# A change to a kernel

A Trainium2 kernel in Tile. Each change is traced through the code before it is run; then its result is given, and at the end why.

## The inputs

From the reference program:

~~~python
D_MODEL = 1024
BATCH = 1
SEQ = 1024
DEPTH = 1
PLE_DIM = 256
LRU_WIDTH = D_MODEL
LRU_BLOCKS = 8
LRU_BLOCK = LRU_WIDTH // LRU_BLOCKS
CONV_WIDTH = 4
LRU_C = 8.0
GLA_HEADS = 4
GLA_DK = D_MODEL // 2 // GLA_HEADS
GLA_DV = D_MODEL // GLA_HEADS
GLA_GATE_RANK = 16
GLA_TAU = 16.0
GLA_CHUNK = 64
PEER_HEADS = 8
PEER_KEYS = 128
PEER_EXPERTS = PEER_KEYS * PEER_KEYS
PEER_TOPK = 16
PEER_QDIM = 128
PEER_HALF = PEER_QDIM // 2
PEER_TOKEN_BLOCK = 128
DN_ALPHA = (2.0 * DEPTH) ** 0.25
DN_BETA = (8.0 * DEPTH) ** -0.25
LN_EPS = 1e-5
RMS_EPS = 1e-6
IN_SPLITS = (LRU_WIDTH, LRU_WIDTH, GLA_HEADS * GLA_DK, GLA_HEADS * GLA_DK,
             GLA_HEADS * GLA_DV, GLA_HEADS * GLA_DV, GLA_GATE_RANK, D_MODEL, D_MODEL)
IN_WIDTH = sum(IN_SPLITS)
kernel_name = "hawk_gla_peer_deepnorm_hybrid"
_first_inputs = setup_inputs
~~~

The reference program's inputs, by name, type and shape:

~~~text
x: float32 [1, 1024, 1024]
p: float32 [1, 1, 1024, 256]
w_in: float32 [1, 1024, 7184]
conv_w: float32 [1, 4, 1024]
conv_b: float32 [1, 1024]
lru_wr: float32 [1, 8, 128, 128]
lru_br: float32 [1, 8, 128]
lru_wi: float32 [1, 8, 128, 128]
lru_bi: float32 [1, 8, 128]
lru_lambda: float32 [1, 1024]
gla_wf2: float32 [1, 16, 512]
gla_bf: float32 [1, 512]
gla_norm_g: float32 [1, 1024]
w_out: float32 [1, 1024, 1024]
ln1_g: float32 [1, 1024]
ln1_b: float32 [1, 1024]
peer_wq: float32 [1, 1024, 1024]
peer_subkeys: float32 [1, 8, 2, 128, 64]
peer_u: float32 [1, 16384, 1024]
peer_v: float32 [1, 16384, 1024]
ple_gate_w: float32 [1, 1024, 1024]
ple_proj_w: float32 [1, 256, 1024]
ln2_g: float32 [1, 1024]
ln2_b: float32 [1, 1024]
~~~

## The kernel

This version passes the check below. Parts that the changes do not touch are left out, as marked.

~~~python
from contextlib import ExitStack
import concourse.bass as bass
import concourse.tile as tile
from concourse import mybir
from concourse.masks import make_identity
from concourse._compat import with_exitstack
F32 = mybir.dt.float32
F32R = mybir.dt.float32r
BF16 = mybir.dt.bfloat16
I32 = mybir.dt.int32
U32 = mybir.dt.uint32
AF = mybir.ActivationFunctionType
ALU = mybir.AluOpType
AX = mybir.AxisListType
PSUM = bass.MemoryType.PSUM
P = 128
T = 1024
D = 1024
KD = D // P
HT = 512
UT = 256
NH = T // HT
TT = HT // P
HEADS = 8
TOPK = 16
NSEL = HEADS * TOPK
KEYS = 128
ALPHA = 2.0 ** 0.25
LN_EPS = 1e-5
RMS_EPS = 1e-6
# ... lines 31 to 36 stand in the diff
    nc = tc.nc
# ... lines 38 to 59 stand in the diff
    make_identity(nc, ident)
    ones = mconst.tile([P, 1], F32, name="ones")
    nc.vector.memset(ones, 1.0)
    zeros_bf = mconst.tile([P, P], BF16, name="zeros_bf")
# ... lines 64 to 68 left out
    conv_w = load("conv_w", a["conv_w"], [P, 8, 4])
    conv_b = load("conv_b", a["conv_b"], [P, 8])
# ... lines 71 to 73 left out
    gla_bf = load("gla_bf", a["gla_bf"], [P, 4])
# ... lines 75 to 77 left out
    subk = load("subkeys", a["subkeys"], [P, HEADS, KEYS])
    nc.vector.tensor_scalar(gla_g, gla_g, 0.5, None, op0=ALU.mult)
    def row_bcast(t, src):
        nc.sync.dma_start(t, bass.AP(tensor=src.tensor, offset=src.offset, ap=[[0, P], [1, D]]))
# ... lines 82 to 88 stand in the diff
    j32i = mconst.tile([P, 1], I32, name="j32i")
    nc.vector.tensor_single_scalar(j32i, jcol, 31, op=ALU.bitwise_and)
    irow = mconst.tile([P, 32], I32, name="irow")
# ... lines 92 to 115 left out
    c4 = mconst.tile([P, 8], F32, name="c4")
# ... lines 117 to 120 left out
    nc.scalar.activation(e0, e0, AF.Exp, scale=-1.0)
# ... lines 122 to 126 left out
    for n in (15, 13, 11, 9, 7, 5, 3, 1):
        nc.vector.tensor_mul(e2, e2, e1)
        nc.vector.tensor_scalar(e2, e2, 1.0 / n, None, op0=ALU.add)
    nc.vector.scalar_tensor_tensor(e2, e2, 2.0, e0, op0=ALU.mult, op1=ALU.mult)
# ... lines 131 to 140 stand in the diff
    def mm3(o, wh, wl, xh, xl, first, last):
        nc.tensor.matmul(o, wh, xh, start=first, stop=False)
        nc.tensor.matmul(o, wh, xl, start=False, stop=False)
        nc.tensor.matmul(o, wl, xh, start=False, stop=last)
    def weights(src, name, shape):
        raw = wpool.tile(shape, F32, name=f"raw_{name}", tag="wraw")
        nc.sync.dma_start(raw, src)
        h = wpool.tile(shape, F32R, name=f"wh_{name}", tag="wh")
        l = wpool.tile(shape, F32R, name=f"wl_{name}", tag="wl")
        split(h, l, raw)
        return h, l
    def matT(src, X, name):
        wh, wl = weights(src, name, [P, KD, P])
# ... lines 154 to 160 stand in the diff
        kk = kd // n
        W = [weights(src[:, j * kk:(j + 1) * kk], name, [P, kk, 256]) for j in range(n)]
        for c in range(TT):
# ... lines 164 to 172 stand in the diff
    nc.vector.memset(h_last, 0.0)
    S = []
    for h in range(4):
        s_t = mconst.tile([P, 256], F32, name=f"S{h}")
        nc.vector.memset(s_t, 0.0)
        S.append(s_t)
    def lru_block(hf, n, X, m):
        zx = lru.tile([P, 3 + HT], F32, name="zx")
# ... lines 181 to 225 stand in the diff
        split(wh, wl, wfl)
        o = pz("pfl")
        for k in range(KD):
            mm3(o[:16], wh[:, k], wl[:, k], X[0][:, k], X[1][:, k], k == 0, k == KD - 1)
        fl = gla.tile([16, HT], F32, name="fl")
        nc.scalar.activation(fl, o[:16], AF.Copy)
        return fl
    def gla_head(hf, h, X, fl, m):
        o = pz("pf")
        nc.tensor.matmul(o, wf2[:, h * P:(h + 1) * P], fl, start=True, stop=True)
# ... lines 236 to 249 stand in the diff
        o = matT(a["w_z"][20 + h], X, "zk")
        k_ = gla.tile([P, HT], F32, name="k_")
        nc.scalar.activation(k_, o, AF.Copy)
# ... lines 253 to 266 stand in the diff
        pb = pz("pb")
        for c in range(TT):
            nc.tensor.matmul(pb[:, c * P:(c + 1) * P], rn[:, c:c + 1].to_broadcast([P, P]), ident, start=True, stop=True)
# ... lines 270 to 275 stand in the diff
            tr = gla.tile([P, HT], F32, name="tr")
            nc.scalar.activation(tr, o, AF.Tanh, scale=0.5)
            nc.vector.scalar_tensor_tensor(tr, tr, 1.0, o, op0=ALU.add, op1=ALU.mult)
            nc.vector.tensor_mul(oT[:, e], oT[:, e], tr)
            o = matT(a["w_z"][48 + n], X, "gb")
            tb = gla.tile([P, HT], F32, name="tb", tag="tr")
# ... lines 282 to 309 stand in the diff
            else:
                nc.vector.tensor_mul(Qv[:, :, 0, :], Qv[:, :, 0, :], Pv[:, :, 1, s - 1:s].to_broadcast([P, nb, s]))
            nc.vector.tensor_mul(Pv[:, :, 1, :], Pv[:, :, 1, :], Pv[:, :, 0, s - 1:s].to_broadcast([P, nb, s]))
# ... lines 313 to 323 stand in the diff
            nc.tensor.matmul(A[0:64, 64:128], ks[64][:, c, :], qs[64][:, c, :], start=False, stop=False,
                             skip_group_check=True)
            for b in range(2):
                nc.tensor.matmul(A[64 * b:64 * b + 32, 64 * b + 32:64 * b + 64], ks[32][:, 2 * c + b, :],
                                 qs[32][:, 2 * c + b, :], start=False, stop=b == 1, skip_group_check=True)
            for n, s in enumerate((16, 8, 4, 2, 1, 0)):
                kk = ks[s] if s else k_
                qq = qs[s] if s else q
                for b in range(4):
                    bs = slice(c * P + 32 * b, c * P + 32 * b + 32)
                    nc.tensor.matmul(B[32 * b:32 * b + 32, n, :], kk[:, bs], qq[:, bs], start=True, stop=True,
                                     skip_group_check=True)
            Bm = gla.tile([P, 6, 32], F32, name="Bm")
            nc.vector.tensor_mul(Bm, B, lmask)
            Dg = gla.tile([P, 32], F32, name="Dg")
            nc.vector.tensor_reduce(Dg, Bm.rearrange("p l i -> p i l"), axis=AX.X, op=ALU.add)
            AT = gla.tile([P, 4, 32], F32, name="AT", bufs=2)
# ... lines 341 to 363 stand in the diff
        return h, l
    def mixer(hf):
        X = act_split("x")
        for k in range(KD):
            raw = wpool.tile([P, HT], F32, name="xraw", tag="wraw")
            nc.sync.dma_start(raw, a["xT"][:, k, hf * HT:(hf + 1) * HT])
            split(X[0][:, k], X[1][:, k], raw)
# ... lines 371 to 379 stand in the diff
    def layer_norm(y, o, g, b, w):
        st = small.tile([P, 2, 6], F32, name=f"st{w}")
        for j in range(2):
# ... lines 383 to 385 left out
        rs = small.tile([P, 1], F32, name=f"rs{w}")
        nc.scalar.activation(rs, mv[:, 1:2], AF.Sqrt, bias=eps_l)
        nc.vector.reciprocal(rs, rs)
# ... lines 389 to 395 stand in the diff
            nc.vector.scalar_tensor_tensor(M[1][:, k], m[:, k], 0.5, M[0][:, k], op0=ALU.mult, op1=ALU.subtract)
        y = gla.tile([P, TT, D], F32, name="y", tag="m")
        for c in range(TT):
            t0 = hf * HT + c * P
            nc.sync.dma_start(y[:, c], a["x"][t0:t0 + P])
        for j in range(4):
# ... lines 402 to 408 stand in the diff
        for c in range(TT):
            layer_norm(y[:, c], y[:, c], ln1_g, ln1_b, 1)
            nc.sync.dma_start(x1_d[hf * TT + c], y[:, c])
            for k4 in range(2):
                o = pz("pt")
                for k in range(4):
                    kk = 4 * k4 + k
# ... lines 416 to 420 left out
        for h in range(HEADS):
# ... lines 422 to 424 left out
            sc = gla.tile([P, TT, 256], F32, name="sc_st", tag="v")
            o = [pz(f"psc{hp}") for hp in range(2)]
            for c in range(TT):
                ts = slice(c * P, (c + 1) * P)
                for hp in range(2):
                    pp = slice(64 * hp, 64 * hp + 64)
                    nc.tensor.matmul(o[hp][:, ts], qh[pp, ts], subk[pp, h], start=True, stop=True)
            for hp in range(2):
# ... lines 433 to 528 stand in the diff
        for s in range(NSEL):
            ug = gath.tile([P, D], F32, name="ug", tag="rows")
# ... lines 531 to 562 stand in the diff
        bt = gath.tile([P, D], F32, name="bt", tag="rows")
        nc.sync.dma_start(bt, base_d[ti])
        for e in range(2):
            es = slice(e * 512, (e + 1) * 512)
# ... lines 567 to 597 stand in the diff
                nc.sync.dma_start(raw, src)
                h = d_p.tile(shape, F32R, name=f"{name}h")
                l = d_p.tile(shape, F32R, name=f"{name}l")
                split(h, l, raw)
                return h, l
            def load_g(g):
                G = []
# ... lines 605 to 609 left out
            def hidden(g, i, G):
                o = hps.tile([P, HT], F32, name="ph", tag="h")
# ... lines 612 to 617 left out
                for q in range(2):
                    wq = w[:, 256 * q:256 * q + 256].rearrange("p (b t) -> p b t", t=16)
                    nc.vector.tensor_mul(wq, wq, G[q][:, :, i])
# ... lines 621 to 626 stand in the diff
                o = [vps.tile([P, 512], F32, name=f"pv{c}", tag="v") for c in range(TT)]
                for i in range(8):
                    r = (8 * g + i) * P
                    vh, vl = split_d(a["peer_v"][r:r + P, es], "v", [P, 512])
# ... lines 631 to 636 stand in the diff
                    else:
                        nc.vector.tensor_add(acc[c][:, es], acc[c][:, es], o[c])
            G = load_g(0)
            W = [hidden(0, i, G) for i in range(8)]
            for g in range(NG):
                value(g, W, 0)
                Wn = []
                if g + 1 < NG:
                    G = load_g(g + 1)
                    Wn += [hidden(g + 1, i, G) for i in range(RING - 8)]
                value(g, W, 1)
# ... lines 648 to 665 stand in the diff
    def cols(w, n):
        k = w.shape[0] // P
# ... lines 668 to 674 left out
    o["w_flow"] = c(w[:, 5120:5136].reshape(KD, P, 16).transpose(1, 0, 2))
    o["conv_w"] = c(g["conv_w"][0].reshape(4, 8, P).transpose(2, 1, 0))
    for n in ("conv_b", "lru_br", "lru_bi", "lru_lambda", "gla_norm_g"):
# ... lines 678 to 685 stand in the diff
    o["ple_proj_w"] = cols(g["ple_proj_w"][0], 4)
    o["peer_wq"] = cols(g["peer_wq"][0], 8)
# ... lines 688 to 711 left out
~~~

## The check

Each version is built for the chip and then run in the instruction-level simulator with its race detector on. The run must end, and the outputs must be finite and agree with the reference within bounds. A version can fail by a data race, a semaphore race, a deadlock, NaN or inf, wrong values, a read of memory that it has not written, or a refusal by the build. The simulator fills memory that was never written with NaN and refuses most reads of bytes that still belong to an earlier tile. Tile gives a tile its slot at its first write; tiles of one tag take their slots in the order in which the code first writes them, while other ready work may be reordered; a deadlock over slots is found when the kernel is built. The race detector takes semaphore waits and drains, with what follows from them, as order. Queue order serves between TensorE's matmuls and transposes, except in the row-tile case below; on another engine it does not order a compute instruction's write after an earlier compute instruction's read, whatever the distance. It also counts as data races, when nothing orders them, two engines on one PSUM bank and 32-partition quadrant, reads included; two matmuls from different row tiles of one tiling mode into one bank and quadrant; and two Pool instructions in which different Q7 cores both read or both write the same 16 partitions, the cores being counted from each operand's start partition. A wait on an engine's compute instruction covers its earlier compute instructions. Most reads of SBUF or PSUM bytes last written under another tensor's name are refused, padding included.

## Change 1, to the kernel above

~~~diff
--- before.py
+++ after.py
@@ -31,6 +31,11 @@
 NEG = -3.0e38
 ROWS = 6
 RING = 10
+RATE = (0.8, 0.8, 0.8, 0.65)
+GT = (0, 1, 6, 7)
+DT = (4, 5, 2, 3)
+DT_AT = ((2,), (3,), (), (), ())
+ORDER = "GABGAGAGBGAGBGBGG"
 LEVELS = (1, 2, 4, 8, 16, 32, 64)
 @with_exitstack
 def kernel_body(ctx: ExitStack, tc: tile.TileContext, a: dict, out: bass.AP, tap=None):
@@ -38,22 +43,25 @@
     const = ctx.enter_context(tc.tile_pool(name="const", bufs=1))
     acts = ctx.enter_context(tc.tile_pool(name="acts", bufs=1))
     peer = ctx.enter_context(tc.tile_pool(name="peer", bufs=1))
-    keep = ctx.enter_context(tc.tile_pool(name="keep", bufs=4))
+    keep = ctx.enter_context(tc.tile_pool(name="keep", bufs=3))
+    rt = ctx.enter_context(tc.tile_pool(name="rt", bufs=1))
     small = ctx.enter_context(tc.tile_pool(name="small", bufs=2))
     gath = ctx.enter_context(tc.tile_pool(name="gath", bufs=ROWS))
     ps_f = ctx.enter_context(tc.tile_pool(name="ps_f", bufs=1, space=PSUM))
     dram = ctx.enter_context(tc.tile_pool(name="dram", bufs=1, space=bass.MemoryType.DRAM))
     mctx = ctx.enter_context(ExitStack())
+    gla = mctx.enter_context(tc.tile_pool(name="gla", bufs=1))
+    wpool = mctx.enter_context(tc.tile_pool(name="wpool", bufs=2))
     mconst = mctx.enter_context(tc.tile_pool(name="mconst", bufs=1))
-    wpool = mctx.enter_context(tc.tile_pool(name="wpool", bufs=2))
-    lru = mctx.enter_context(tc.tile_pool(name="lru", bufs=1))
-    gla = mctx.enter_context(tc.tile_pool(name="gla", bufs=1))
-    rt = mctx.enter_context(tc.tile_pool(name="rt", bufs=1))
     ps = mctx.enter_context(tc.tile_pool(name="ps", bufs=1, space=PSUM))
+    lctx = mctx.enter_context(ExitStack())
+    lru = lctx.enter_context(tc.tile_pool(name="lru", bufs=2))
+    psg = lctx.enter_context(tc.tile_pool(name="psg", bufs=1, space=PSUM))
     x1_d = dram.tile([T // P, P, D], F32, name="x1_d")
     base_d = dram.tile([T // P, P, D], F32, name="base_d")
     g_d = dram.tile([KEYS // 8, P, HT // 16, 8, 16], F32, name="g_d")
     sc_d = dram.tile([T // P, P, HEADS, 2 * KEYS], F32, name="sc_d")
+    xs_d = dram.tile([2, P, KD, HT // 2], F32, name="xs_d")
     def pz(name):
         return ps.tile([P, 512], F32, name=name, tag="pz", bufs=3)
     ident = const.tile([P, P], F32, name="ident")
@@ -82,7 +90,7 @@
         return t
     iota128 = const.tile([P, P], F32, name="iota128")
     nc.gpsimd.iota(iota128, pattern=[[1, P]], base=0, channel_multiplier=0, allow_small_or_imprecise_dtypes=True)
-    iota16 = mconst.tile([P, TOPK], F32, name="iota16")
+    iota16 = const.tile([P, TOPK], F32, name="iota16")
     nc.gpsimd.iota(iota16, pattern=[[1, TOPK]], base=0, channel_multiplier=0, allow_small_or_imprecise_dtypes=True)
     jcol = mconst.tile([P, 1], I32, name="jcol")
     nc.gpsimd.iota(jcol, pattern=[[0, 1]], base=0, channel_multiplier=1)
@@ -131,10 +139,36 @@
     nc.vector.tensor_scalar(c4, lam, -1.0, 0.0, op0=ALU.mult, op1=ALU.max)
     nc.vector.tensor_add(c4, c4, e2)
     nc.vector.tensor_scalar(c4, c4, 4.0, None, op0=ALU.mult)
+    nz = mconst.tile([P, 8], F32, name="nz")
+    nc.vector.tensor_scalar(nz, c4, -2.0, None, op0=ALU.mult)
+    half = mconst.tile([P, 1], F32, name="half")
+    nc.vector.memset(half, 0.5)
+    minus1 = mconst.tile([P, 1], F32, name="minus1")
+    nc.vector.memset(minus1, -1.0)
+    ngla_bf = mconst.tile([P, 4], F32, name="ngla_bf")
+    nc.vector.tensor_scalar(ngla_bf, gla_bf, -1.0, None, op0=ALU.mult)
+    QS, KS = {}, {}
+    for lv in (1, 2, 4, 8, 16):
+        QS[lv] = mconst.tile([P, UT], F32, name=f"qs{lv}")
+        nc.gpsimd.memset(QS[lv], 0.0)
+        if lv > 1:
+            KS[lv] = mconst.tile([P, UT], F32, name=f"ks{lv}")
+            nc.gpsimd.memset(KS[lv], 0.0)
     eps_r = mconst.tile([P, 1], F32, name="eps_r")
     nc.vector.memset(eps_r, RMS_EPS)
     eps_l = const.tile([P, 1], F32, name="eps_l")
     nc.vector.memset(eps_l, LN_EPS)
+    flow = {"it": None, "credit": 0.0, "rate": 0.0, "routing": False}
+    def pump(t):
+        if flow["it"] is None:
+            return
+        flow["credit"] += t * flow["rate"]
+        while flow["credit"] > 0:
+            try:
+                flow["credit"] -= next(flow["it"])
+            except StopIteration:
+                flow["it"] = None
+                return
     def split(h, l, src):
         nc.scalar.activation(h, src, AF.Copy)
         nc.vector.tensor_tensor(l, src, h, op=ALU.subtract)
@@ -154,7 +188,10 @@
         o = pz(f"p{name}")
         for k in range(KD):
             mm3(o, wh[:, k], wl[:, k], X[0][:, k], X[1][:, k], k == 0, k == KD - 1)
+        pump(5.2)
         return o
+    def rows(X):
+        return [[x[:, k] for k in range(KD)] for x in X]
     def mat(src, X, name, kd, done):
         o = [pz(f"p{name}{c}").rearrange("p (c e) -> p c e", c=2) for c in range(TT // 2)]
         n = max(kd // 4, 1)
@@ -164,9 +201,10 @@
             ts = slice(c * P, (c + 1) * P)
             for k in range(kd):
                 wh, wl = W[k // kk]
-                mm3(o[c // 2][:, c % 2], X[0][:, k, ts], X[1][:, k, ts], wh[:, k % kk], wl[:, k % kk],
+                mm3(o[c // 2][:, c % 2], X[0][k][:, ts], X[1][k][:, ts], wh[:, k % kk], wl[:, k % kk],
                     k == 0, k == kd - 1)
             done(c, o[c // 2][:, c % 2])
+            pump(0.33 * kd)
     conv_tail = mconst.tile([P, 8, 3], F32, name="conv_tail")
     nc.vector.memset(conv_tail, 0.0)
     h_last = mconst.tile([P, 8], F32, name="h_last")
@@ -181,45 +219,50 @@
         nc.vector.tensor_copy(zx[:, :3], conv_tail[:, n])
         o = matT(a["w_z"][n], X, "zx")
         nc.scalar.activation(zx[:, 3:], o, AF.Copy)
+        ua = lru.tile([P, HT], F32, name="ua")
+        nc.scalar.activation(ua, o, AF.Identity, bias=conv_b[:, n:n + 1], scale=conv_w[:, n, 3:4])
         if hf + 1 < NH:
             nc.vector.tensor_copy(conv_tail[:, n], zx[:, HT:HT + 3])
-        wr = lru.tile([P, P], F32, name="wr", bufs=2)
-        wi = lru.tile([P, P], F32, name="wi", bufs=2)
-        nc.sync.dma_start(wr, a["lru_wr"][n])
-        nc.sync.dma_start(wi, a["lru_wi"][n])
-        ua = lru.tile([P, HT], F32, name="ua")
-        nc.vector.tensor_scalar(ua, zx[:, 3:], conv_w[:, n, 3:4], conv_b[:, n:n + 1], op0=ALU.mult, op1=ALU.add)
+        wri = lru.tile([P, 2, P], F32, name="wri")
+        nc.sync.dma_start(wri, a["lru_wri"][n])
         for j in (2, 1, 0):
             nc.vector.scalar_tensor_tensor(ua, zx[:, j:j + HT], conv_w[:, n, j:j + 1], ua, op0=ALU.mult, op1=ALU.add)
+        yield
         pr = pz("pr")
-        nc.tensor.matmul(pr, wr, ua, start=True, stop=True)
+        nc.tensor.matmul(pr, wri[:, 0], ua, start=True, stop=True)
         pi = pz("pi")
-        nc.tensor.matmul(pi, wi, ua, start=True, stop=True)
+        nc.tensor.matmul(pi, wri[:, 1], ua, start=True, stop=True)
+        pump(1.7)
         r = lru.tile([P, HT], F32, name="r")
         nc.scalar.activation(r, pr, AF.Sigmoid, bias=lru_br[:, n:n + 1])
         iu = lru.tile([P, HT], F32, name="iu")
         nc.scalar.activation(iu, pi, AF.Sigmoid, bias=lru_bi[:, n:n + 1])
         nc.vector.tensor_mul(iu, iu, ua)
+        c0 = lru.tile([P, HT], F32, name="c0", tag="gy")
+        nc.scalar.activation(c0, r, AF.Exp, scale=nz[:, n:n + 1])
         nc.scalar.activation(r, r, AF.Tanh, scale=c4[:, n:n + 1])
+        nc.scalar.activation(c0, c0, AF.Identity, bias=half, scale=0.5)
         c = lru.tile([P, HT], F32, name="c")
-        nc.vector.tensor_scalar(c, r, 1.0, None, op0=ALU.add)
-        nc.vector.reciprocal(c, c)
+        nc.vector.scalar_tensor_tensor(c, r, 1.0, c0, op0=ALU.add, op1=ALU.mult)
+        nc.vector.scalar_tensor_tensor(c, c, 2.0, c0, op0=ALU.subtract, op1=ALU.mult)
         nc.scalar.activation(r, r, AF.Sqrt)
-        nc.vector.scalar_tensor_tensor(iu, iu, 2.0, c, op0=ALU.mult, op1=ALU.mult)
+        nc.vector.scalar_tensor_tensor(iu, iu, -2.0, c, op0=ALU.mult, op1=ALU.mult)
         nc.vector.tensor_mul(iu, iu, r)
-        nc.vector.tensor_scalar(c, c, 2.0, -1.0, op0=ALU.mult, op1=ALU.add)
-        h = lru.tile([P, HT], F32, name="h")
-        nc.vector.tensor_tensor_scan(h, c, iu, h_last[:, n:n + 1], op0=ALU.mult, op1=ALU.add)
+        nc.scalar.activation(c, c, AF.Identity, bias=minus1, scale=-2.0)
+        nc.vector.tensor_tensor_scan(iu, c, iu, h_last[:, n:n + 1], op0=ALU.mult, op1=ALU.add)
         if hf + 1 < NH:
-            nc.vector.tensor_copy(h_last[:, n:n + 1], h[:, HT - 1:HT])
+            nc.vector.tensor_copy(h_last[:, n:n + 1], iu[:, HT - 1:HT])
+        yield
         o = matT(a["w_z"][8 + n], X, "zy")
         gy = lru.tile([P, HT], F32, name="gy")
         nc.scalar.activation(gy, o, AF.Gelu)
-        nc.vector.tensor_mul(h, h, gy)
+        nc.vector.tensor_mul(iu, iu, gy)
+        yield
         o = matT(a["w_z"][40 + n], X, "ga")
         tg = lru.tile([P, HT], F32, name="tg", tag="gy")
         nc.scalar.activation(tg, o, AF.Tanh, scale=0.5)
-        nc.vector.scalar_tensor_tensor(m[:, n], tg, 1.0, h, op0=ALU.add, op1=ALU.mult)
+        nc.vector.scalar_tensor_tensor(m[:, n], tg, 1.0, iu, op0=ALU.add, op1=ALU.mult)
+        yield
     def gla_flow(X):
         wh = gla.tile([P, KD, 16], F32R, name="wfh")
         wl = gla.tile([P, KD, 16], F32R, name="wfl_")
@@ -236,14 +279,17 @@
         al = gla.tile([P, HT], F32, name="al")
         ab = gla.tile([P, HT], F32, name="ab")
         nc.scalar.activation(ab, o, AF.Abs, bias=gla_bf[:, h:h + 1])
-        nc.vector.tensor_scalar(al, o, gla_bf[:, h:h + 1], 0.0, op0=ALU.add, op1=ALU.min)
+        nc.scalar.activation(al, o, AF.Relu, bias=ngla_bf[:, h:h + 1], scale=-1.0)
         nc.scalar.activation(ab, ab, AF.Exp, scale=-1.0)
         nc.scalar.activation(ab, ab, AF.Ln, bias=1.0)
-        nc.vector.tensor_sub(al, al, ab)
-        nc.scalar.activation(al, al, AF.Tanh, scale=1.0 / 32.0)
-        nc.vector.tensor_scalar(al, al, -1.0, 1.0, op0=ALU.mult, op1=ALU.add)
-        nc.vector.reciprocal(al, al)
-        nc.vector.tensor_scalar(al, al, 2.0, -1.0, op0=ALU.mult, op1=ALU.add)
+        nc.vector.tensor_add(al, al, ab)
+        c0 = gla.tile([P, HT], F32, name="c0", tag="tr")
+        nc.scalar.activation(c0, al, AF.Exp, scale=-1.0 / 16.0)
+        nc.scalar.activation(al, al, AF.Tanh, scale=-1.0 / 32.0)
+        nc.scalar.activation(c0, c0, AF.Identity, bias=half, scale=0.5)
+        nc.vector.scalar_tensor_tensor(al, al, 1.0, c0, op0=ALU.subtract, op1=ALU.mult)
+        nc.vector.scalar_tensor_tensor(al, al, 2.0, c0, op0=ALU.add, op1=ALU.mult)
+        nc.scalar.activation(al, al, AF.Identity, bias=minus1, scale=2.0)
         o = matT(a["w_z"][16 + h], X, "zq")
         q_ = gla.tile([P, HT], F32, name="q_")
         nc.scalar.activation(q_, o, AF.Copy, scale=128.0 ** -0.5)
@@ -253,14 +299,21 @@
         v = gla.tile([P, TT, 256], F32, name="v")
         def v_done(c, o):
             nc.scalar.activation(v[:, c], o, AF.Copy)
-        mat(a["w_v"][h], X, "zv", KD, v_done)
+        mat(a["w_v"][h], rows(X), "zv", KD, v_done)
+        yield
         oT = gla.tile([P, 2, HT], F32, name="oT")
-        pn = pz("pn")
         for u in range(HT // UT):
-            gla_unit(hf, h, u, al[:, u * UT:(u + 1) * UT], q_[:, u * UT:(u + 1) * UT], k_[:, u * UT:(u + 1) * UT],
-                     v[:, u * UT // P:(u + 1) * UT // P], oT[:, :, u * UT:(u + 1) * UT], pn)
+            yield from gla_unit(hf, h, u, al[:, u * UT:(u + 1) * UT], q_[:, u * UT:(u + 1) * UT],
+                                k_[:, u * UT:(u + 1) * UT], v[:, u * UT // P:(u + 1) * UT // P],
+                                oT[:, :, u * UT:(u + 1) * UT])
         if tap and hf == 0:
             tap(f"oT{h}", oT)
+        sq = gla.tile([P, 2, HT], F32, name="sq", tag="v")
+        nc.scalar.activation(sq, oT, AF.Square)
+        pn = pz("pn")
+        for g in range(TT):
+            for e in range(2):
+                nc.tensor.matmul(pn[:, g:g + 1], sq[:, e, g * P:(g + 1) * P], ones, start=e == 0, stop=e == 1)
         rn = gla.tile([P, TT], F32, name="rn")
         nc.scalar.activation(rn, pn[:, :TT], AF.Sqrt, bias=eps_r, scale=1.0 / 256.0)
         nc.vector.reciprocal(rn, rn)
@@ -270,6 +323,7 @@
         for e in range(2):
             n = 2 * h + e
             nc.vector.scalar_tensor_tensor(oT[:, e], oT[:, e], gla_g[:, n:n + 1], pb, op0=ALU.mult, op1=ALU.mult)
+        yield
         for e in range(2):
             n = 2 * h + e
             o = matT(a["w_z"][32 + n], X, "gr")
@@ -282,28 +336,27 @@
             nc.scalar.activation(tb, o, AF.Tanh, scale=0.5)
             nc.vector.scalar_tensor_tensor(oT[:, e], tb, 1.0, oT[:, e], op0=ALU.add, op1=ALU.mult)
             nc.vector.tensor_add(m[:, n], m[:, n], oT[:, e])
-    def gla_unit(hf, h, u, Pd, q, k_, v, oT, pn):
+        yield
+    def gla_unit(hf, h, u, Pd, q, k_, v, oT):
         qs, ks = {}, {}
         Qd = gla.tile([P, UT], F32, name="Qd")
         for s in LEVELS:
             nb = UT // (2 * s)
             Pv = Pd.rearrange("p (n two s) -> p n two s", two=2, s=s)
             Qv = Qd.rearrange("p (n two s) -> p n two s", two=2, s=s)
+            qv = q.rearrange("p (n two s) -> p n two s", two=2, s=s)
+            kv = k_.rearrange("p (n two s) -> p n two s", two=2, s=s)
             if s <= 16:
-                qs[s] = gla.tile([P, UT], F32, name=f"qs{s}")
-                nc.vector.tensor_mul(qs[s], q, Pd)
-                if s == 1:
-                    ks[s] = k_
-                else:
-                    ks[s] = gla.tile([P, UT], F32, name=f"ks{s}")
-                    nc.vector.tensor_mul(ks[s], k_, Qd)
+                qs[s] = QS[s]
+                ks[s] = KS[s] if s > 1 else k_
+                qo = qs[s].rearrange("p (n two s) -> p n two s", two=2, s=s)[:, :, 1, :]
+                ko = ks[s].rearrange("p (n two s) -> p n two s", two=2, s=s)[:, :, 0, :]
             else:
-                qs[s] = gla.tile([P, nb, s], F32, name=f"qs{s}")
-                ks[s] = gla.tile([P, nb, s], F32, name=f"ks{s}")
-                qv = q.rearrange("p (n two s) -> p n two s", two=2, s=s)
-                kv = k_.rearrange("p (n two s) -> p n two s", two=2, s=s)
-                nc.vector.tensor_mul(qs[s], qv[:, :, 1, :], Pv[:, :, 1, :])
-                nc.vector.tensor_mul(ks[s], kv[:, :, 0, :], Qv[:, :, 0, :])
+                qo = qs[s] = gla.tile([P, nb, s], F32, name=f"qs{s}")
+                ko = ks[s] = gla.tile([P, nb, s], F32, name=f"ks{s}")
+            nc.vector.tensor_mul(qo, qv[:, :, 1, :], Pv[:, :, 1, :])
+            if s > 1:
+                nc.vector.tensor_mul(ko, kv[:, :, 0, :], Qv[:, :, 0, :])
             if s == 1:
                 nc.vector.tensor_copy(Qv[:, :, 0, :], Pv[:, :, 1, :])
                 nc.vector.memset(Qv[:, :, 1, :], 1.0)
@@ -313,11 +366,11 @@
         qP = gla.tile([P, UT], F32, name="qP")
         nc.vector.tensor_mul(qP, q, Pd)
         nc.vector.tensor_mul(Qd, k_, Qd)
-        sq = gla.tile([P, 2, UT], F32, name="sq", tag="ab")
+        yield
         for c in range(UT // P):
             cs = slice(c * P, (c + 1) * P)
             g = u * (UT // P) + c
-            pA = ps.tile([P, 320], F32, name="pA", tag="pA")
+            pA = psg.tile([P, 320], F32, name="pA")
             A = pA[:, :P]
             B = pA[:, P:].rearrange("p (l i) -> p l i", i=32)
             nc.tensor.matmul(A, zeros_bf, zeros_bf, start=True, stop=False, skip_group_check=True)
@@ -341,23 +394,22 @@
             nc.vector.tensor_tensor(AT, Dg[:, None, :].to_broadcast([P, 4, 32]),
                                     bmask[:, :, None].to_broadcast([P, 4, 32]), op=ALU.mult)
             nc.vector.tensor_add(AT, AT, A.rearrange("p (b i) -> p b i", b=4))
-            po = ps.tile([P, 2, P], F32, name="po", tag="po")
+            po = psg.tile([P, 2, P], F32, name="po")
             for e in range(2):
                 es = slice(e * P, (e + 1) * P)
                 nc.tensor.matmul(po[:, e], S[h][:, es], qP[:, cs], start=True, stop=False)
                 nc.tensor.matmul(po[:, e], v[:, c, es], AT, start=False, stop=True)
             nc.scalar.activation(oT[:, :, cs], po, AF.Copy)
-            nc.scalar.activation(sq[:, :, cs], po, AF.Square)
-            for e in range(2):
-                nc.tensor.matmul(pn[:, g:g + 1], sq[:, e, cs], ones, start=e == 0, stop=e == 1, skip_group_check=True)
             if hf + 1 < NH or g + 1 < TT:
-                pk = ps.tile([P, 384], F32, name="pk", tag="pk")
+                pk = psg.tile([P, 384], F32, name="pk")
                 nc.tensor.transpose(pk[:, :P], Qd[:, cs], ident)
                 kT = gla.tile([P, P], F32, name="kT", bufs=2)
                 nc.scalar.activation(kT, pk[:, :P], AF.Copy)
                 nc.tensor.matmul(pk[:, P:], kT, v[:, c, :], start=True, stop=True)
                 nc.vector.scalar_tensor_tensor(S[h], S[h], Pd[:, (c + 1) * P - 1:(c + 1) * P], pk[:, P:],
                                                op0=ALU.mult, op1=ALU.add)
+            pump(2.5)
+            yield
     def act_split(name):
         h = acts.tile([P, KD, HT], F32R, name=f"{name}h", tag="acth")
         l = acts.tile([P, KD, HT], F32R, name=f"{name}l", tag="actl")
@@ -371,9 +423,13 @@
         m = gla.tile([P, KD, HT], F32, name="m")
         fl = gla_flow(X)
         for h in range(4):
-            lru_block(hf, 2 * h, X, m)
-            lru_block(hf, 2 * h + 1, X, m)
-            gla_head(hf, h, X, fl, m)
+            A = lru_block(hf, 2 * h, X, m)
+            B = lru_block(hf, 2 * h + 1, X, m)
+            G = gla_head(hf, h, X, fl, m)
+            for x in ORDER:
+                next({"A": A, "B": B, "G": G}[x])
+            for x in (A, B, G):
+                assert next(x, None) is None
         if tap:
             tap(f"m{hf}", m)
         return m
@@ -389,7 +445,7 @@
         nc.vector.tensor_scalar(o, y, mv[:, 0:1], rs, op0=ALU.subtract, op1=ALU.mult)
         nc.vector.tensor_mul(o, o, g)
         nc.vector.tensor_add(o, o, b)
-    def post(hf, m):
+    def post(hf, m, scored, block):
         M = act_split("m")
         for k in range(KD):
             nc.scalar.activation(M[0][:, k], m[:, k], AF.Copy, scale=0.5)
@@ -402,7 +458,7 @@
             js = slice(j * 256, (j + 1) * 256)
             def mix_done(c, o):
                 nc.vector.scalar_tensor_tensor(y[:, c, js], y[:, c, js], ALPHA, o, op0=ALU.mult, op1=ALU.add)
-            mat(a["w_out"][j], M, "mix", KD, mix_done)
+            mat(a["w_out"][j], rows(M), "mix", KD, mix_done)
         X = act_split("x1")
         ln1_g = row_bcast(gla.tile([P, D], F32, name="ln1_g", tag="v"), a["ln1_g"])
         ln1_b = row_bcast(gla.tile([P, D], F32, name="ln1_b", tag="oT"), a["ln1_b"])
@@ -433,96 +489,128 @@
                 nc.scalar.activation(sc[:, :, hp * KEYS:(hp + 1) * KEYS], o[hp].rearrange("p (c k) -> p c k", c=TT), AF.Copy)
             for c in range(TT):
                 nc.sync.dma_start(sc_d[hf * TT + c, :, h], sc[:, c])
+            scored(h)
         E = []
         for k in range(2):
             raw = wpool.tile([P, HT], F32, name="eraw", tag="wraw")
             nc.sync.dma_start(raw, a["pT"][:, k, hf * HT:(hf + 1) * HT])
             E.append(raw)
-        Eh = lru.tile([P, 2, HT], F32R, name="Eh", tag="h")
-        El = lru.tile([P, 2, HT], F32R, name="El", tag="c")
+        Eh = [gla.tile([P, HT], F32R, name=f"Eh{k}", tag=t) for k, t in ((0, "al"), (1, "ab"))]
+        El = [gla.tile([P, HT], F32R, name=f"El{k}", tag=t) for k, t in ((0, "q_"), (1, "k_"))]
         for k in range(2):
-            split(Eh[:, k], El[:, k], E[k])
+            split(Eh[k], El[k], E[k])
         for j in range(4):
             js = slice(j * 256, (j + 1) * 256)
+            block(j)
             tg = gla.tile([P, TT, 256], F32, name="tge", tag="oT")
             def gate_done(c, o):
                 nc.scalar.activation(tg[:, c], o, AF.Tanh, scale=0.5)
-            mat(a["ple_gate_w"][j], X, "plg", KD, gate_done)
+            mat(a["ple_gate_w"][j], rows(X), "plg", KD, gate_done)
             def proj_done(c, o):
                 nc.vector.scalar_tensor_tensor(tg[:, c], tg[:, c], 1.0, o, op0=ALU.add, op1=ALU.mult)
                 nc.vector.scalar_tensor_tensor(tg[:, c], y[:, c, js], 2.0 * ALPHA, tg[:, c], op0=ALU.mult, op1=ALU.add)
                 nc.sync.dma_start(base_d[hf * TT + c, :, js], tg[:, c])
             mat(a["ple_proj_w"][j], (Eh, El), "plp", 2, proj_done)
         return X
+    def drain(it):
+        for _ in it:
+            pass
     HG = 4
-    def route(ti, dense):
-        gate = keep.tile([P, NSEL], F32, name="gate")
-        keys = rt.tile([P, 2, NSEL], F32, name="keys")
+    def route(ti, dense, R):
+        flow["routing"] = True
+        if dense:
+            K3 = acts.tile([P, 3, P], F32, name="K3", bufs=TT)
+            gate = K3[:, 2]
+        else:
+            gate = keep.tile([P, NSEL], F32, name="gate")
+        v16 = rt.tile([P, 2 * HEADS, TOPK], F32, name="v16")
+        i16 = rt.tile([P, 2 * HEADS, TOPK], U32, name="i16")
         for g in range(HEADS // HG):
             sc = rt.tile([P, 2 * HG, KEYS], F32, name="sc")
             nc.sync.dma_start(sc, sc_d[ti, :, g * HG:(g + 1) * HG].rearrange("p h (two k) -> p (h two) k", two=2))
-            v16 = rt.tile([P, 2 * HG, TOPK], F32, name="v16")
-            i16 = rt.tile([P, 2 * HG, TOPK], U32, name="i16")
-            for n in range(2 * HG):
-                nc.vector.max(v16[:, n, 0:8], sc[:, n])
-                nc.vector.max_index(i16[:, n, 0:8], v16[:, n, 0:8], sc[:, n])
-                nc.vector.match_replace(sc[:, n], v16[:, n, 0:8], sc[:, n], NEG)
-                nc.vector.max(v16[:, n, 8:16], sc[:, n])
-                nc.vector.max_index(i16[:, n, 8:16], v16[:, n, 8:16], sc[:, n])
-            i16f = rt.tile([P, 2 * HG, TOPK], F32, name="i16f")
-            nc.vector.tensor_copy(i16f, i16)
-            v2 = v16.rearrange("p (h two) k -> p h two k", two=2)
-            i2 = i16f.rearrange("p (h two) k -> p h two k", two=2)
-            cand = rt.tile([P, HG, TOPK, TOPK], F32, name="cand", tag="sc")
-            bs = rt.tile([P, HG, TOPK], F32, name="bs")
-            bp = rt.tile([P, HG, TOPK], U32, name="bp")
-            B4 = [P, HG, TOPK, TOPK]
-            nc.vector.tensor_tensor(cand, v2[:, :, 0, :, None].to_broadcast(B4),
-                                    v2[:, :, 1, None, :].to_broadcast(B4), op=ALU.add)
-            for h in range(HG):
-                cf = cand[:, h].rearrange("p i j -> p (i j)")
-                nc.vector.max(bs[:, h, 0:8], cf)
-                nc.vector.max_index(bp[:, h, 0:8], bs[:, h, 0:8], cf)
-                nc.vector.match_replace(cf, bs[:, h, 0:8], cf, NEG)
-                nc.vector.max(bs[:, h, 8:16], cf)
-                nc.vector.max_index(bp[:, h, 8:16], bs[:, h, 8:16], cf)
-            rk = rt.tile([P, 2, HG, TOPK], U32, name="rk")
-            nc.vector.tensor_single_scalar(rk[:, 0], bp, 4, op=ALU.logical_shift_right)
-            nc.vector.tensor_single_scalar(rk[:, 1], bp, 15, op=ALU.bitwise_and)
-            gs = slice(g * HG * TOPK, (g + 1) * HG * TOPK)
-            rkf = rt.tile([P, 2, HG, TOPK], F32, name="rkf")
-            nc.vector.tensor_copy(rkf, rk)
+            for m in range(2 * HG):
+                n = 2 * HG * g + m
+                nc.vector.max(v16[:, n, 0:8], sc[:, m])
+                nc.vector.max_index(i16[:, n, 0:8], v16[:, n, 0:8], sc[:, m])
+                nc.vector.match_replace(sc[:, m], v16[:, n, 0:8], sc[:, m], NEG)
+                nc.vector.max(v16[:, n, 8:16], sc[:, m])
+                nc.vector.max_index(i16[:, n, 8:16], v16[:, n, 8:16], sc[:, m])
+                yield 1.0
+        i16f = rt.tile([P, 2 * HEADS, TOPK], F32, name="i16f")
+        nc.vector.tensor_copy(i16f, i16)
+        v2 = v16.rearrange("p (h two) k -> p h two k", two=2)
+        i2 = i16f.rearrange("p (h two) k -> p h two k", two=2)
+        cand = rt.tile([P, HEADS, 80], F32, name="cand", tag="sc")
+        nc.vector.tensor_tensor(cand[:, :, 0:16], v2[:, :, 1, :], v2[:, :, 0, 0:1].to_broadcast([P, HEADS, 16]), op=ALU.add)
+        nc.vector.tensor_tensor(cand[:, :, 16:72].rearrange("p h (i j) -> p h i j", j=8),
+                                v2[:, :, 0, 1:8, None].to_broadcast([P, HEADS, 7, 8]),
+                                v2[:, :, 1, None, 0:8].to_broadcast([P, HEADS, 7, 8]), op=ALU.add)
+        nc.vector.tensor_tensor(cand[:, :, 72:80], v2[:, :, 0, 8:16], v2[:, :, 1, 0:1].to_broadcast([P, HEADS, 8]), op=ALU.add)
+        yield 1.0
+        bs = rt.tile([P, HEADS, TOPK], F32, name="bs")
+        bp = rt.tile([P, HEADS, TOPK], U32, name="bp")
+        for h in range(HEADS):
+            cf = cand[:, h]
+            nc.vector.max(bs[:, h, 0:8], cf)
+            nc.vector.max_index(bp[:, h, 0:8], bs[:, h, 0:8], cf)
+            nc.vector.match_replace(cf, bs[:, h, 0:8], cf, NEG)
+            nc.vector.max(bs[:, h, 8:16], cf)
+            nc.vector.max_index(bp[:, h, 8:16], bs[:, h, 8:16], cf)
+            yield 0.7
+        rk = rt.tile([P, 2, NSEL], U32, name="rk")
+        bpf = bp.rearrange("p h k -> p (h k)")
+        nc.vector.tensor_single_scalar(rk[:, 0], bpf, 3, op=ALU.logical_shift_right)
+        nc.vector.tensor_single_scalar(rk[:, 1], bpf, 7, op=ALU.bitwise_and)
+        rkf = rt.tile([P, 2, NSEL], F32, name="rkf")
+        nc.vector.tensor_copy(rkf, rk)
+        w = rt.tile([P, NSEL], F32, name="w", tag="w2")
+        e8 = rt.tile([P, NSEL], F32, name="e8")
+        nc.vector.tensor_copy(w, bpf)
+        nc.vector.tensor_scalar(w, w, -72.0, 0.0, op0=ALU.add, op1=ALU.max)
+        nc.vector.tensor_scalar(e8, rkf[:, 0], 1.0, 8.0, op0=ALU.is_equal, op1=ALU.mult)
+        nc.vector.tensor_add(rkf[:, 1], rkf[:, 1], e8)
+        nc.vector.tensor_sub(rkf[:, 1], rkf[:, 1], w)
+        nc.vector.tensor_scalar(rkf[:, 0], rkf[:, 0], -1.0, 0.0, op0=ALU.add, op1=ALU.max)
+        nc.vector.tensor_add(rkf[:, 0], rkf[:, 0], w)
+        yield 1.5
+        keys = K3[:, :2] if dense else rt.tile([P, 2, NSEL], F32, name="keys", tag="rk")
+        B4 = [P, HG, TOPK, TOPK]
+        for g in range(HEADS // HG):
+            hs = slice(g * HG, (g + 1) * HG)
             for p in range(2):
-                nc.vector.tensor_tensor(cand, rkf[:, p, :, :, None].to_broadcast(B4),
+                rv = rkf[:, p].rearrange("p (h k) -> p h k", k=TOPK)[:, hs]
+                eq = rt.tile(B4, F32, name="eq", tag="sc")
+                nc.vector.tensor_tensor(eq, rv[:, :, :, None].to_broadcast(B4),
                                         iota16[:, None, None, :].to_broadcast(B4), op=ALU.is_equal)
-                nc.vector.tensor_tensor(cand, cand, i2[:, :, p, None, :].to_broadcast(B4), op=ALU.mult)
-                nc.vector.tensor_reduce(keys[:, p, gs].rearrange("p (h k) -> p h k", h=HG), cand, axis=AX.X, op=ALU.add)
-            gv = gate[:, gs].rearrange("p (h k) -> p h k", h=HG)
-            nc.vector.tensor_tensor(gv, bs, bs[:, :, 0:1].to_broadcast([P, HG, TOPK]), op=ALU.subtract)
-            nc.scalar.activation(gv, gv, AF.Exp)
-            sm = rt.tile([P, HG], F32, name="sm")
-            nc.vector.tensor_reduce(sm, gv, axis=AX.X, op=ALU.add)
-            nc.vector.reciprocal(sm, sm)
-            nc.vector.tensor_tensor(gv, gv, sm[:, :, None].to_broadcast([P, HG, TOPK]), op=ALU.mult)
-        o = pz("pidx")
+                nc.vector.tensor_tensor(eq, eq, i2[:, hs, p, None, :].to_broadcast(B4), op=ALU.mult)
+                nc.vector.tensor_reduce(keys[:, p].rearrange("p (h k) -> p h k", k=TOPK)[:, hs], eq, axis=AX.X, op=ALU.add)
+                yield 3.4
+        gv = gate.rearrange("p (h k) -> p h k", h=HEADS)
+        nc.vector.tensor_tensor(gv, bs, bs[:, :, 0:1].to_broadcast([P, HEADS, TOPK]), op=ALU.subtract)
+        nc.scalar.activation(gv, gv, AF.Exp)
+        sm = rt.tile([P, HEADS], F32, name="sm")
+        nc.vector.tensor_reduce(sm, gv, axis=AX.X, op=ALU.add)
+        nc.vector.reciprocal(sm, sm)
+        nc.vector.tensor_tensor(gv, gv, sm[:, :, None].to_broadcast([P, HEADS, TOPK]), op=ALU.mult)
         if dense:
-            T3 = acts.tile([P, 3, P], F32, name="T3", bufs=TT)
-            for n, x in enumerate((keys[:, 0], keys[:, 1], gate)):
-                nc.tensor.transpose(o[:, n * P:(n + 1) * P], x, ident)
-            nc.scalar.activation(T3, o[:, :3 * P].rearrange("p (n t) -> p n t", n=3), AF.Copy)
-            return T3
-        idf = rt.tile([P, NSEL], F32, name="idf")
+            R[ti] = K3
+            flow["routing"] = False
+            return
+        idf = rt.tile([P, NSEL], F32, name="idf", tag="e8")
         nc.vector.scalar_tensor_tensor(idf, keys[:, 0], float(KEYS), keys[:, 1], op0=ALU.mult, op1=ALU.add)
         idx = keep.tile([P, NSEL], I32, name="idx")
         nc.vector.tensor_copy(idx, idf)
+        o = ps_f.tile([P, D], F32, name="pidx", tag="ffn")
         nc.tensor.transpose(o[:, :P], idf, ident)
         idxT = keep.tile([P, P], I32, name="idxT")
         nc.vector.tensor_copy(idxT, o[:, :P])
         if tap:
             tap(f"idx{ti}", idx)
             tap(f"gate{ti}", gate)
-        return idx, idxT, gate
-    def gather_tile(ti, idx, idxT, gate):
+        R[ti] = (idx, idxT, gate)
+        flow["routing"] = False
+        yield 1.0
+    def gather_u(ti, idx, idxT, gate, H):
         x1 = peer.tile([P, D], F32, name="x1g")
         nc.sync.dma_start(x1, x1_d[ti])
         hid = small.tile([P, NSEL], F32, name="hid")
@@ -531,32 +619,61 @@
             nc.gpsimd.indirect_dma_start(out=ug, out_offset=None, in_=a["peer_u"],
                                          in_offset=bass.IndirectOffsetOnAxis(ap=idx[:, s:s + 1], axis=0))
             nc.vector.scalar_tensor_tensor(ug, ug, 1.0, x1, op0=ALU.mult, op1=ALU.mult, accum_out=hid[:, s:s + 1])
+            yield 1.46
         if tap:
             tap(f"hid{ti}", hid)
         nc.scalar.activation(hid, hid, AF.Gelu)
         nc.vector.tensor_mul(hid, hid, gate)
+        H.append(hid)
+    def gather_v(ti, idx, idxT, gate, H):
         ffn = ps_f.tile([P, D], F32, name="ffn")
-        nc.tensor.transpose(ffn[:, :P], hid, ident)
+        nc.tensor.transpose(ffn[:, :P], H[0], ident)
         pw = small.tile([P, P], F32, name="pw")
         nc.scalar.activation(pw, ffn[:, :P], AF.Copy)
-        R = 8
-        for ph in range(32 // R):
-            w32 = peer.tile([P, 4, R, 32], F32, name="w32")
-            nc.gpsimd.memset(w32, 0.0)
+        N = 4
+        for ph in range(32 // N):
+            w32 = peer.tile([P, 4, N, 32], F32, name="w32", bufs=2)
+            nc.vector.memset(w32, 0.0)
             for c in range(4):
-                dst = w32[:, c].rearrange("p r e -> p (r e)")[:, ph * R:ph * R + (R - 1) * 33 + 1:33]
-                nc.vector.tensor_copy(dst, pw[:, 32 * c + ph * R:32 * c + ph * R + R])
-            for r in range(R):
+                dst = w32[:, c].rearrange("p r e -> p (r e)")[:, ph * N:ph * N + (N - 1) * 33 + 1:33]
+                nc.vector.tensor_copy(dst, pw[:, 32 * c + ph * N:32 * c + ph * N + N])
+            for r in range(N):
                 for c in range(4):
-                    t = 32 * c + ph * R + r
+                    t = 32 * c + ph * N + r
                     vg = gath.tile([P, D], F32, name="vg", tag="rows")
                     nc.gpsimd.indirect_dma_start(out=vg, out_offset=None, in_=a["peer_v"],
                                                  in_offset=bass.IndirectOffsetOnAxis(ap=idxT[:, t:t + 1], axis=0))
                     for e in range(2):
                         nc.tensor.matmul(ffn[32 * c:32 * c + 32, e * 512:(e + 1) * 512], w32[:, c, r],
                                          vg[:, e * 512:(e + 1) * 512], start=ph == 0 and r == 0,
-                                         stop=ph == 32 // R - 1 and r == R - 1, skip_group_check=True)
+                                         stop=ph == 32 // N - 1 and r == N - 1, skip_group_check=True)
+                    yield 1.46
         finish(ti, ffn)
+    def weave(*its):
+        its = list(its)
+        while its:
+            for it in list(its):
+                x = next(it, None)
+                if x is None:
+                    its.remove(it)
+                else:
+                    yield x
+    def chain(*its):
+        for it in its:
+            yield from it
+    def gathers():
+        H = {t: [] for t in GT}
+        yield from route(GT[0], False, R)
+        for c in range(len(GT) + 1):
+            its, rs = [], []
+            if c < len(GT):
+                its.append(gather_u(GT[c], *R[GT[c]], H[GT[c]]))
+            if c + 1 < len(GT):
+                rs.append(route(GT[c + 1], False, R))
+            rs += [route(t, True, R) for t in DT_AT[c]]
+            if c > 0:
+                its.append(gather_v(GT[c - 1], *R[GT[c - 1]], H[GT[c - 1]]))
+            yield from weave(*its, chain(*rs))
     def finish(ti, ffn):
         ln2_g = row_bcast(gath.tile([P, D], F32, name="ln2_g", tag="rows"), a["ln2_g"])
         ln2_b = row_bcast(gath.tile([P, D], F32, name="ln2_b", tag="rows"), a["ln2_b"])
@@ -567,31 +684,43 @@
             nc.vector.scalar_tensor_tensor(bt[:, es], bt[:, es], 0.5, ffn[:, es], op0=ALU.mult, op1=ALU.add)
         layer_norm(bt, bt, ln2_g, ln2_b, 2)
         nc.sync.dma_start(out[ti * P:(ti + 1) * P], bt)
-    def dense_gates(R, g_p, hps):
-        for tb in range(HT // 16):
-            T3 = R[tb * 16 // P]
-            gs = g_p.tile([P, KEYS, 16], F32, name="gst", tag="g")
+    def dense_gates(n, g_b, gps):
+        K3 = R[DT[n]]
+        o = gps.tile([P, 512], F32, name="pk3", tag="g")
+        for j in range(3):
+            nc.tensor.transpose(o[:, j * P:(j + 1) * P], K3[:, j], ident)
+        T3 = g_b.tile([P, 3, P], F32, name="T3")
+        nc.scalar.activation(T3, o[:, :3 * P].rearrange("p (n t) -> p n t", n=3), AF.Copy)
+        N3 = g_b.tile([P, 3, P], F32, name="N3")
+        nc.scalar.activation(N3, o[:, :3 * P].rearrange("p (n t) -> p n t", n=3), AF.Copy, scale=-1.0)
+        for tb in range(P // 16):
+            gs = g_b.tile([P, KEYS, 16], F32, name="gst", tag="g")
             for q in range(4):
-                o = hps.tile([P, 4, KEYS], F32, name="pg", tag="h")
+                o = gps.tile([P, 4, KEYS], F32, name="pg", tag="g")
                 for r in range(4):
-                    t = (tb * 16 + q * 4 + r) % P
-                    oj = g_p.tile([P, P], F32, name="oj", bufs=4)
-                    nc.vector.tensor_scalar(oj, iota128, T3[:, 1, t:t + 1], None, op0=ALU.is_equal)
-                    oi = g_p.tile([P, P], F32, name="oi", bufs=4)
-                    nc.vector.tensor_scalar(oi, iota128, T3[:, 0, t:t + 1], T3[:, 2, t:t + 1], op0=ALU.is_equal,
-                                            op1=ALU.mult)
+                    t = tb * 16 + q * 4 + r
+                    tt = slice(t, t + 1)
+                    oj = g_b.tile([P, P], F32, name="oj", bufs=4)
+                    nc.vector.tensor_scalar(oj, iota128, T3[:, 1, tt], None, op0=ALU.is_equal)
+                    oi = g_b.tile([P, P], F32, name="oi", bufs=4)
+                    if r % 2:
+                        nc.vector.tensor_scalar(oi, iota128, T3[:, 0, tt], T3[:, 2, tt], op0=ALU.is_equal, op1=ALU.mult)
+                    else:
+                        nc.scalar.activation(oi, iota128, AF.Abs, bias=N3[:, 0, tt])
+                        nc.scalar.activation(oi, oi, AF.Relu, bias=T3[:, 2, tt], scale=N3[:, 2, tt])
                     nc.tensor.matmul(o[:, r], oj, oi, start=True, stop=True)
                 nc.scalar.activation(gs[:, :, 4 * q:4 * q + 4].rearrange("p i t -> p t i"), o, AF.Copy)
-            nc.sync.dma_start(g_d[:, :, tb].rearrange("g j i t -> j g (i t)"),
+                pump(0.9)
+            nc.sync.dma_start(g_d[:, :, n * P // 16 + tb].rearrange("g j i t -> j g (i t)"),
                               gs.rearrange("p (g i) t -> p g (i t)", i=8))
-    def dense(X, R):
+            yield
+    def dense(X):
         with ExitStack() as dctx:
             g_p = dctx.enter_context(tc.tile_pool(name="g_p", bufs=2))
             d_p = dctx.enter_context(tc.tile_pool(name="d_p", bufs=3))
             hps = dctx.enter_context(tc.tile_pool(name="hps", bufs=2, space=PSUM))
             vps = dctx.enter_context(tc.tile_pool(name="vps", bufs=4, space=PSUM))
             acc = [d_p.tile([P, D], F32, name=f"acc{c}", bufs=1) for c in range(TT)]
-            dense_gates(R, g_p, hps)
             NG = KEYS // 8
             def split_d(src, name, shape):
                 raw = d_p.tile(shape, F32, name=f"{name}r")
@@ -621,6 +750,7 @@
                 wh = d_p.tile([P, HT], F32R, name="wdh", bufs=RING)
                 wl = d_p.tile([P, HT], F32R, name="wdl", bufs=RING)
                 split(wh, wl, w)
+                pump(5.2)
                 return wh, wl
             def value(g, W, e):
                 es = slice(e * 512, (e + 1) * 512)
@@ -631,6 +761,7 @@
                     for c in range(TT):
                         ts = slice(c * P, (c + 1) * P)
                         mm3(o[c], W[i][0][:, ts], W[i][1][:, ts], vh, vl, i == 0, i == 7)
+                    pump(2.6)
                 for c in range(TT):
                     if g == 0:
                         nc.vector.tensor_copy(acc[c][:, es], o[c])
@@ -648,18 +779,48 @@
                 if g + 1 < NG:
                     Wn += [hidden(g + 1, i, G) for i in range(RING - 8, 8)]
                 W = Wn
+            if flow["it"] is not None:
+                drain(flow["it"])
             for c in range(TT):
-                finish(TT + c, acc[c])
-    m = mixer(0)
-    post(0, m)
-    R = [route(c, False) for c in range(TT)]
-    for c in range(TT):
-        gather_tile(c, *R[c])
+                finish(DT[c], acc[c])
+    R = {}
+    def start(h):
+        if h == HEADS - 1:
+            flow["it"] = gathers()
+            flow["rate"] = RATE[0]
+    def nothing(j):
+        pass
+    X = post(0, mixer(0), start, nothing)
+    for n in range(2):
+        nc.sync.dma_start(xs_d[n], X[n][:, :, HT // 2:].bitcast(F32))
+    flow["rate"] = RATE[1]
     m = mixer(1)
-    X = post(1, m)
-    R = [route(TT + c, True) for c in range(TT)]
+    flow["rate"] = RATE[2]
+    lctx.close()
+    with ExitStack() as gctx:
+        g_b = gctx.enter_context(tc.tile_pool(name="g_b", bufs=2))
+        gps = gctx.enter_context(tc.tile_pool(name="gps", bufs=2, space=PSUM))
+        def after(n):
+            while DT[n] not in R:
+                next(flow["it"])
+            return dense_gates(n, g_b, gps)
+        first = chain(after(2), after(3))
+        def scored(h):
+            next(first)
+            next(first)
+        def block(j):
+            if j < 2:
+                while flow["routing"]:
+                    next(flow["it"])
+                drain(route(DT[j], True, R))
+            else:
+                drain(dense_gates(j - 2, g_b, gps))
+        X = post(1, m, scored, block)
     mctx.close()
-    dense(X, R)
+    for n in range(2):
+        nc.sync.dma_start(X[n][:, :, HT // 2:].bitcast(F32), xs_d[n])
+    flow["rate"] = RATE[3]
+    dense(X)
 def layouts(np, i):
     def c(x):
         return np.ascontiguousarray(x)
@@ -678,8 +839,7 @@
         o[n] = c(g[n][0].reshape(8, P).T)
     o["gla_bf"] = c(g["gla_bf"][0].reshape(4, P).T)
     o["gla_wf2"] = c(g["gla_wf2"][0])
-    o["lru_wr"] = c(g["lru_wr"][0])
-    o["lru_wi"] = c(g["lru_wi"][0])
+    o["lru_wri"] = c(np.stack([g["lru_wr"][0], g["lru_wi"][0]], axis=2))
     o["w_v"] = cols(w[:, 3072:4096], 4)
     o["w_out"] = cols(g["w_out"][0], 4)
     o["ple_gate_w"] = cols(g["ple_gate_w"][0], 4)
~~~

### Trace

1. The diff in order.
   - Constants: `GT = (0, 1, 6, 7)`, `DT = (4, 5, 2, 3)`, `DT_AT`, `ORDER`, `RATE`.
   - Pools: `keep` 4→3; `rt` outside `mctx`; `gla`, `wpool` reordered; `lctx` holds `lru` (bufs 2) and `psg`; `xs_d` in DRAM; `iota16` in `const`.
   - Constants `nz`, `half`, `minus1`, `ngla_bf`, `QS`, `KS`; `flow`/`pump`; `mat` indexes `X[0][k]`.
   - `lru_block`, `gla_head`, `gla_unit` become generators with new arithmetic and the `sq`/`pn` norm after the units.
   - `mixer` follows `ORDER`; `post` takes `scored`, `block`; `Eh`, `El` use `gla` tags.
   - `route` is a generator with 80 candidates, `K3`, and `pidx` in tag `ffn`; gathers are split, woven and chained.
   - `dense_gates` per tile with `gps`; the driver saves and restores half of X; `lru_wri` is stacked.

2. PSUM banks. First phase: `ps_f` [P,1024] F32 is 4 KiB, 2 banks; `pz` 3; `psg` pA, po, pk 3; total 8. After `lctx.close()`: 2+3+`gps` 2 = 7. In `dense`: 2+2+4 = 8. It fits in every phase.

3. Do the generator counts match? `gla_head` yields 1 after `v`, then 2×(1+2)=6 in units, 1 after `pb`, 1 at the end: 9. `ORDER` has 9 G, 4 A, 4 B, and `lru_block` has 4 yields. The closing `assert next(x, None) is None` holds. `scored` takes 2 steps for 8 heads = 16, equal to two `dense_gates` of 8 yields. Counts agree.

4. LRU arithmetic. With a = exp(-2·c4·r), `c0 = 0.5a+0.5` and t = tanh(c4·r), 1+t = 2/(1+a), so `(t+1)*c0` is 1 up to table error. `(1-2)*c0` = -c0 is the refined negative reciprocal of (1+t). `-2·(-c0) - 1` = a, as the removed reciprocal gave. GLA mirrors it: `(t-1)*c0` = -1, `(+2)` times c0 = c0, then 2·c0-1. The input sign is handled by `Relu` at scale -1 with `ngla_bf`. Values stay.

5. Does zero-filled `QS`/`KS` cover the unwritten halves? `qo` writes `two=1` and `ko` writes `two=0`; the other halves come from `nc.gpsimd.memset` under the same tile. Halves are fixed per level, so zeros persist across units. `ks[1] = k_` is fully written. The matmuls into `B` read written bytes only.

6. Candidate index map. Column p<16 is row 0, j=p; 16..71 is i=(p>>3)-1, j=p&7; 72..79 is i=8+(p-72), j=0. For p=9: `rkf0` = max(0,0) = 0, `rkf1` = 1+8 = 9. For p=71: 8-1 = 7, j=7. For p=79: w=7, i=8+7=15, j=7-7=0. A top-16 pair needs (i+1)(j+1) at most 16, so the 80 columns suffice.

7. Slots of `keep` at 3. In chunk c, the tiles of GT[c-1], GT[c] and GT[c+1] live together: three. `pidx` shares tag `ffn` (one slot) with the live `ffn` of `gather_v`. Does `ffn` wait on `pidx`? Its release needs `vg`, `w32` and `finish`, none of which reads the new tile's `idxT`. Other ready work can be scheduled past the held transpose, so no cycle is visible.

8. Which half is restored? `X[n][:, :, HT // 2:]` of pass 0 holds tokens 256..511, tiles 2 and 3, saved to `xs_d`. Pass 1's first half is tiles 4 and 5. After the restore the columns are 4,5,2,3, which is `DT`. The bitcast keeps both DMA sides F32, so no cast is asked. The names and tile numbers match.

9. Who writes the scores each `route` reads? The writer is `nc.sync.dma_start(sc_d[hf * TT + c, :, h], sc[:, c])`: `post(0)` writes tiles 0..3, `post(1)` writes 4..7. The reader is `nc.sync.dma_start(sc, sc_d[ti, :, g * HG:(g + 1) * HG]...)`. In `gathers`: chunk 0 has `route(GT[1]=1)`, then `route(2)` from `DT_AT[0]`. Chunk 1 appends `route(GT[2]=6)` first, then `rs += [route(t, True, R) for t in DT_AT[c]]` adds `route(3)`. `chain(*rs)` runs tile 6 to its end before tile 3 starts.

10. When must tile 3 be routed? `first = chain(after(2), after(3))` calls both `after` at once, since `after` is an ordinary function that returns a generator. `after(3)` runs `while DT[n] not in R: next(flow["it"])` with `DT[3]` = 3. The only other routes outside `gathers` are those in `block` for j<2, tiles 4 and 5. So the loop must advance through all of `route(6)` and then `route(3)`. This line stands before `X = post(1, m, scored, block)`.

11. Has anything filled `sc_d[6]` by then? Tile 6 is hf=1, c=2, and its eight head slices are written only inside `post(1)`, whose first instruction is traced after step 10. Tile tracks a read against earlier traced writes; the later writes become writes after this read, not its source. So `route(6)` loads 8×128 unwritten floats per partition for g=0, and again for g=1. Pump pace cannot prevent it: if the credit in `mixer(1)` runs less far, `after(3)` does the rest; if it runs further, the read is only earlier.

12. What follows from that load? The never-written DRAM holds NaN in the simulator; in the code `nc.vector.max` takes the loaded scores, indices follow from them and `idx` for tile 6 is built from them. The first bad event is the DMA reading unwritten `sc_d[6]`. `x1_d[6]` could be met the same way by `gather_u`, but only in chunk 2, later than this.

13. Remaining places. `block` waits with `while flow["routing"]`, so two routes never interleave on the single `rt` slots. `K3` has four slots for four dense tiles. The `oi` form abs(iota-i) then relu(gate - gate·abs) gives gate at i and 0 elsewhere; both are legal ScalarE reads. The SBUF total cannot be formed, with the constant lines left out.

14. Weighing: bank counts, index map, arithmetic, slots and X halves close. The read of `sc_d[6]` before `post(1)` is certain on every schedule, because program tracing itself places it first. The forecast is a read of memory never written, with NaN as the next likely label.

Verdict before the run: it reads memory that it has not written, or goes out of bounds (chance of passing: 4 in 100).

### Result

The version produced NaN or inf.

~~~text
NonfiniteError: sc_d_102 has 131072 nan elements, 100%
~~~

## Trying a fix

Steps 9 to 11 found it: `route(6)` is traced before `post(1)` writes `sc_d[6]`. The message's 131072 NaN elements are one such load, 128 partitions × 4 heads × 256. A repair must put tile 3 first and hold tile 6 until head 7 of pass 1 is stored.

~~~diff
--- before.py
+++ after.py
@@ -159,5 +159,5 @@
     eps_l = const.tile([P, 1], F32, name="eps_l")
     nc.vector.memset(eps_l, LN_EPS)
-    flow = {"it": None, "credit": 0.0, "rate": 0.0, "routing": False}
+    flow = {"it": None, "credit": 0.0, "rate": 0.0, "routing": False, "half": 0}
     def pump(t):
         if flow["it"] is None:
@@ -662,4 +662,8 @@
         for it in its:
             yield from it
+    def held_route(ti):
+        while ti // TT > flow["half"]:
+            yield 0.1
+        yield from route(ti, False, R)
     def gathers():
         H = {t: [] for t in GT}
@@ -669,7 +673,7 @@
             if c < len(GT):
                 its.append(gather_u(GT[c], *R[GT[c]], H[GT[c]]))
+            rs += [route(t, True, R) for t in DT_AT[c]]
             if c + 1 < len(GT):
-                rs.append(route(GT[c + 1], False, R))
-            rs += [route(t, True, R) for t in DT_AT[c]]
+                rs.append(held_route(GT[c + 1]))
             if c > 0:
                 its.append(gather_v(GT[c - 1], *R[GT[c - 1]], H[GT[c - 1]]))
@@ -809,4 +813,6 @@
             next(first)
             next(first)
+            if h == HEADS - 1:
+                flow["half"] = 1
         def block(j):
             if j < 2:
~~~

`after(3)` now ends without starting tile 6, and its route reads scores traced earlier. `gather_u(6)` follows that route, so `x1_d[6]` is written too. The positive 0.1 yield drains credit, so `pump` cannot spin, and the hold opens before `block` and the final drain. The 16 steps of `first` stay. The restored F32R columns remain a risk that the NaN could have hidden. Chance of passing: 77 in 100.

The patched version passed the check.

The run confirms that the NaN is gone and that the hidden risk named in the forecast did not appear in the check; the patched version was not run on a chip. The patch cures the fault: tile 3 is routed first, and tile 6 waits for the scores of pass 1. It gives up starting tile 6's route inside `mixer(1)`, where it had no scores to read. Reorder and hold were run only together.

## Why change 1 failed

The deciding rule is Tile's: a read depends on the writes traced before it, and writes traced later are ordered after the read. That unwritten memory is NaN is the stated check.

Before the change, `post(1, m)` stood in full before `R = [route(TT + c, True) for c in range(TT)]`, so each route read scores already traced.

A chip would be harmed: `route(6)` would rank whatever that DRAM held, not tile 6's scores, and gather the wrong experts (not run).

The trace in hindsight. The predicted event is right, but the run reports it as NaN, which step 14 ranked only as "the next likely label".

Steps 9 to 11 decided it and hold. The recounts of banks (8, 7, 8), yields (9, 4, 4 and 16) and candidate columns agree with the code.

Step 12's `x1_d[6]` is not a second fault even in the failing version. `after(3)` stops about half way through the 128 rounds of chunk 1, with a cost of about 190 left, and the pumps of `post(1)` before its `x1_d` stores add a credit of only about 34, so `gather_u` for tile 6 is traced after those stores. In the patched version it also needs `R[6]`, now held behind scores traced after the `x1_d` stores.

Step 7 found no cycle over slots but had no build to confirm it, and step 13 could not form the SBUF sum. The patched version keeps those tiles and pools and builds, so both doubts are settled for it.

To carry over. When a generator that is advanced early feeds several tiles through one ordered chain, find the furthest point that each early advance can reach and check that every tile read on the way has its writes earlier in program order.
